# A change to a kernel

A Trainium2 kernel in Tile. Each change is traced through the code before it is run; then its result is given, and at the end why.

## The inputs

From the reference program:

~~~python
D_MODEL = 1024
BATCH = 1
SEQ = 2048
DEPTH = 1
N_GROUPS = 4
GROUP_WIDTH = D_MODEL // N_GROUPS
HEADS_PER_GROUP = 4
HEAD_DIM = GROUP_WIDTH // HEADS_PER_GROUP
DIFF_QK_DIM = HEAD_DIM // 2
D_FF = 4 * D_MODEL
CHUNK = 64
Q_BLOCK = 128
CONV_WIDTH = 4
NORM_EPS = 1e-6
IN_WIDTHS = (GROUP_WIDTH,) * 4 + (GROUP_WIDTH,) * 3 + (GROUP_WIDTH,) * 4 + (HEADS_PER_GROUP,) + (GROUP_WIDTH,) * 4 + (HEADS_PER_GROUP,) * 2
IN_COLS = 15 * GROUP_WIDTH + 3 * HEADS_PER_GROUP
kernel_name = "hybrid_parallel_groups_hgrn2_diff_fox_mlstm"
_drawn_inputs = setup_inputs
def setup_inputs(seed: int = 0) -> dict:
    key = jax.random.key(seed)
    ks = jax.random.split(key, 24)
    D, G, H, L = D_MODEL, GROUP_WIDTH, HEADS_PER_GROUP, DEPTH
    nrm = jax.random.normal
    f32 = jnp.float32
    return {
        "x": nrm(ks[0], (BATCH, SEQ, D), f32),
        "c": nrm(ks[1], (BATCH, D), f32),
        "w_ada": nrm(ks[2], (L, D, 6 * D), f32) * 0.5 * D ** -0.5,
        "b_ada": 0.01 * nrm(ks[3], (L, 6 * D), f32),
        "norm_mix_gain": 1.0 + 0.05 * nrm(ks[4], (L, D), f32),
        "norm_ff_gain": 1.0 + 0.05 * nrm(ks[5], (L, D), f32),
        "w_in": nrm(ks[6], (L, D, IN_COLS), f32) * D ** -0.5,
        "w_out": nrm(ks[7], (L, D, D), f32) * D ** -0.5,
        "hg_lb_logits": 0.5 * nrm(ks[8], (L, G), f32),
        "hg_norm_gain": 1.0 + 0.05 * nrm(ks[9], (L, HEAD_DIM), f32),
        "diff_qn_gain": 1.0 + 0.05 * nrm(ks[10], (L, DIFF_QK_DIM), f32),
        "diff_kn_gain": 1.0 + 0.05 * nrm(ks[11], (L, DIFF_QK_DIM), f32),
        "diff_lambda": 0.1 * nrm(ks[12], (L, 4, DIFF_QK_DIM), f32),
        "diff_sub_gain": 1.0 + 0.05 * nrm(ks[13], (L, HEAD_DIM), f32),
        "fox_qn_gain": 1.0 + 0.05 * nrm(ks[14], (L, HEAD_DIM), f32),
        "fox_kn_gain": 1.0 + 0.05 * nrm(ks[15], (L, HEAD_DIM), f32),
        "fox_f_bias": jnp.linspace(1.0, 4.0, H, dtype=f32)[None, :] + 0.01 * nrm(ks[16], (L, H), f32),
        "mlstm_conv": nrm(ks[17], (L, CONV_WIDTH, 2 * G), f32) * CONV_WIDTH ** -0.5,
        "mlstm_i_bias": 0.01 * nrm(ks[18], (L, H), f32),
        "mlstm_f_bias": jnp.linspace(3.0, 6.0, H, dtype=f32)[None, :] + 0.01 * nrm(ks[19], (L, H), f32),
        "w_ff1": nrm(ks[20], (L, D, D_FF), f32) * D ** -0.5,
        "w_ff2": nrm(ks[21], (L, D_FF, D), f32) * D_FF ** -0.5,
    }
def setup_inputs(seed=0):
    import zlib
    import numpy as np
    out = dict(_drawn_inputs(seed))
    spreads = {}
    factors = {'b_ada': 3.581,
     'norm_mix_gain': 4.061,
     'hg_norm_gain': 8.0,
     'diff_qn_gain': 8.0,
     'diff_kn_gain': 8.0,
     'diff_lambda': 5.894,
     'diff_sub_gain': 36.481,
     'fox_qn_gain': 21.798,
     'fox_kn_gain': 23.573,
     'mlstm_i_bias': 200.0,
     'norm_ff_gain': 8.0,
     'mlstm_conv': 3.647}
    for name, (base, spread) in spreads.items():
        noise = np.random.default_rng([zlib.crc32(name.encode()), seed]).standard_normal(out[name].shape)
        drawn = base * np.exp(spread * noise) if base else spread * noise
        out[name] = __import__('jax').numpy.asarray(drawn.astype(out[name].dtype))
    for name, factor in factors.items():
        out[name] = (out[name] * factor).astype(out[name].dtype)
    return out
~~~

## The kernel

This version passes the check below. Parts that the changes do not touch are left out, as marked.

~~~python
from collections import deque
from contextlib import ExitStack
import concourse.bass as bass
import concourse.tile as tile
from concourse import mybir
from concourse._compat import with_exitstack
from concourse.masks import make_identity
F32 = mybir.dt.float32
F32R = mybir.dt.float32r
BF16 = mybir.dt.bfloat16
U8 = mybir.dt.uint8
AF = mybir.ActivationFunctionType
ALU = mybir.AluOpType
AX = mybir.AxisListType
PSUM = bass.MemoryType.PSUM
DRAM = bass.MemoryType.DRAM
P = 128
S = 2048
D = 1024
KT = D // P
H = 4
G = 256
HD = 64
DQ = 32
DFF = 4096
CT = 512
NC = S // CT
TB = CT // P
EPS = 1e-6
BIG = 1e30
XMIN = -41.5
LAM_INIT = 0.2
SLOPES = [2.0 ** (-8.0 * (h + 1) / H) for h in range(H)]
O_HQ, O_HF, O_HI, O_HG = 0, 256, 512, 768
O_DQ, O_DK, O_DV = 1024, 1280, 1536
O_FQ, O_FK, O_FV, O_FG, O_FF = 1792, 2048, 2304, 2560, 2816
O_MQ, O_MK, O_MV, O_MO, O_MI = 2820, 3076, 3332, 3588, 3844
WCOLS = 268
class Slots:
    def __init__(self, tiles, name=""):
        self.tiles = list(tiles)
        self.free_ = deque(range(len(self.tiles)))
        self.name = name
        self.low = len(self.tiles)
    def get(self):
        if not self.free_:
            raise RuntimeError(f"no slot left in {self.name}")
        i = self.free_.popleft()
        self.low = min(self.low, len(self.free_))
        return i
    def put(self, *idx):
        self.free_.extend(idx)
    def __getitem__(self, i):
        return self.tiles[i]
@with_exitstack
def hybrid_block(ctx: ExitStack, tc: tile.TileContext, a: dict, out: bass.AP, dbg: dict):
    nc = tc.nc
    cnt = [0]
    def nm(s):
        cnt[0] += 1
        return f"{s}_{cnt[0]}"
    def f32(ap):
        return ap.bitcast(F32)
    nc.scalar.preload_act_table_set("natural_log_exp_and_others")
    cp = ctx.enter_context(tc.tile_pool(name="const", bufs=1))
    sm = ctx.enter_context(tc.tile_pool(name="small", bufs=2))
    wp = ctx.enter_context(tc.tile_pool(name="weights", bufs=1))
    dr = ctx.enter_context(tc.tile_pool(name="scratch", bufs=1, space=DRAM))
    pp = ctx.enter_context(tc.tile_pool(name="psum", bufs=1, space=PSUM))
    ap = ctx.enter_context(tc.tile_pool(name="arena", bufs=1))
    NFA, NFB, NLS, NST, KST = dbg.get("mem", (18, 18, 12, 4, 2))
    AR = ap.tile([P, (28 + NLS) * 512], F32R, name="AR")
    LW = NFA * 512 + NFB * 520
    AF_ = ap.tile([P, max(LW + NST * KST * WCOLS, 17408)], F32, name="AF")
    hTh = AR[:, 0:4096].rearrange("p (k t) -> p k t", k=KT)
    hTl = AR[:, 4096:8192].rearrange("p (k t) -> p k t", k=KT)
    def cutup(arena, w0, n, w):
        return Slots([arena[:, w0 + i * w:w0 + (i + 1) * w] for i in range(n)])
    LQ = 8192 + NLS * 512
    LS = cutup(AR, 8192, NLS, CT)
    QS = cutup(AR, LQ, 4, CT)
    TS = cutup(AR, LQ + 2048, 4, CT)
    KS = cutup(AR, LQ + 4096, 4, CT)
    FA = cutup(AF_, 0, NFA, CT)
    FB = cutup(AF_, NFA * 512, NFB, 520)
    raws = cutup(AF_, LW, NST, KST * WCOLS)
    tw = [LW - 4 * 520]
    def setup_tile(p, n):
        w = tw[0]
        tw[0] += n
        assert tw[0] <= LW
        return AF_[:p, w:w + n]
    banks = [pp.tile([P, 512], F32, name=f"bank{i}") for i in range(8)]
    rings = dbg.get("st", (2, 2, 1, 3, 0))
    psl = {}
    for tag, n, b in zip("STODR", rings, (sum(rings[:i]) for i in range(5))):
        psl[tag] = Slots(banks[b:b + n]) if n else psl["D"]
    psl["O"] = Slots([b[:, i * 256:(i + 1) * 256] for b in psl["O"].tiles for i in range(2)])
    def ps(tag):
        s = psl[tag]
        i = s.get()
        s.put(i)
        return s[i]
    def small(shape, tag, bufs=2, dtype=F32):
        return sm.tile(shape, dtype, tag=tag, name=nm(tag), bufs=bufs)
    ident = cp.tile([P, P], F32, name="ident")
    make_identity(nc, ident)
    identb = cp.tile([P, P], BF16, name="identb")
    nc.gpsimd.tensor_copy(identb, ident)
    ones = cp.tile([P, P], F32, name="ones")
    nc.vector.memset(ones, 1.0)
    rows1 = setup_tile(64, P)
    rows2 = setup_tile(32, P)
    cols = cp.tile([P, 96], F32, name="cols")
    R_C, R_G1, R_B, R_G2, R_FQ, R_FK, R_DQ, R_DK, R_SUB, R_HG, R_LB, R_CV = 0, 8, 16, 64, 72, 73, 74, 75, 76, 77, 78, 80
    def col(r):
        return cols[:, r:r + 1]
    nc.sync.dma_start(rows1[R_C:R_C + 8], a["c"].rearrange("o (r p) -> (o r) p", p=P))
    nc.sync.dma_start(rows1[R_G1:R_G1 + 8], a["norm_mix_gain"].rearrange("o (r p) -> (o r) p", p=P))
    nc.sync.dma_start(rows1[R_B:R_B + 48], a["b_ada"].rearrange("o (r p) -> (o r) p", p=P))
    pst = ps("R")
    nc.tensor.transpose(pst[:, :64], rows1, ident[:64, :64])
    nc.vector.tensor_copy(cols[:, 0:64], pst[:, :64])
    cact = cp.tile([P, KT], F32, name="cact")
    ce = setup_tile(P, KT)
    nc.scalar.activation(ce, cols[:, R_C:R_C + 8], AF.Exp, scale=-1.0)
    nc.vector.tensor_scalar_add(ce, ce, 1.0)
    nc.vector.reciprocal(ce, ce)
    nc.vector.tensor_mul(cact, cols[:, R_C:R_C + 8], ce)
    whi = Slots([wp.tile([P, KT, WCOLS], F32R, name=f"whi{i}") for i in range(2)])
    wlo = Slots([wp.tile([P, KT, WCOLS], F32R, name=f"wlo{i}") for i in range(2)])
    def ring(s):
        i = s.get()
        s.put(i)
        return s[i]
    def soon(key):
        return tc.high_priority(dbg.get("soon", {"b": 100}).get(key, 0))
    def split_w(r, h, l, e=None):
        if (e or dbg.get("hi", "act")) == "act":
            nc.scalar.activation(h, r, AF.Copy)
        else:
            nc.vector.tensor_copy(h, r)
        nc.gpsimd.tensor_tensor(l, r, f32(h), ALU.subtract)
    def load_w(pieces, n, stage=raws):
        h, l = ring(whi), ring(wlo)
        step = stage[0].shape[1] // n
        for k0 in range(0, KT, step):
            ks = slice(k0, k0 + step)
            r = ring(stage)[:, :step * n].rearrange("p (k n) -> p k n", k=step)
            for c0, src in pieces:
                w = src.shape[-1]
                nc.sync.dma_start(r[:, :, c0:c0 + w], src[k0 * P:(k0 + step) * P].rearrange("(k p) n -> p k n", p=P))
            split_w(r, h[:, ks, :n], l[:, ks, :n])
        return h, l
    w_in = a["w_in"][0]
    w_ada = a["w_ada"][0]
    mod = cp.tile([P, 48], F32, name="mod")
    cact32 = setup_tile(P, KT * 32).rearrange("p (k n) -> p k n", n=32)
    nc.vector.tensor_copy(cact32, cact.unsqueeze(2).broadcast_to([P, KT, 32]))
    sel = cp.tile([P, 1], F32, name="sel")
    nc.vector.tensor_reduce(sel, ident.rearrange("p (q n) -> p q n", n=32)[:, :, 0], AX.X, ALU.add)
    def ada_first(g):
        po = ps("S")
        for k in range(KT):
            t = ring(FA)
            (nc.sync, nc.scalar)[k % 2].dma_start(t, w_ada[k * P:(k + 1) * P, g * 512:(g + 1) * 512])
            q = k % 4
            nc.tensor.matmul(po[q * 32:(q + 1) * 32, :], cact32[:, k, :], t, start=(k < 4), stop=(k >= 4))
        r = ring(FA)
        nc.vector.tensor_copy(r, po)
        pm = ps("T")
        for j in range(4):
            nc.tensor.matmul(pm[:, j:j + 1], r[:, j * P:(j + 1) * P], sel, start=True, stop=True)
        nc.vector.tensor_add(mod[:, 4 * g:4 * g + 4], pm[:, 0:4], cols[:, R_B + 4 * g:R_B + 4 * g + 4])
    def ada(b, acc, raw):
        for u in range(4):
            r = raw[u % 2].rearrange("p (k n) -> p k n", k=2)
            nc.sync.dma_start(r, w_ada[u * 256:(u + 1) * 256, b * G:(b + 1) * G].rearrange("(k p) n -> p k n", p=P))
            for k in range(2):
                ck = cact[:, u * 2 + k:u * 2 + k + 1]
                if u == 0 and k == 0:
                    nc.vector.tensor_scalar_mul(acc, r[:, k], ck)
                else:
                    nc.vector.scalar_tensor_tensor(acc, r[:, k], ck, acc, ALU.mult, ALU.add)
        pm = ps("R")
        for j in range(2):
            nc.tensor.matmul(pm[:, j:j + 1], acc[:, j * P:(j + 1) * P], ones[:, 0:1], start=True, stop=True)
        nc.vector.tensor_add(mod[:, 2 * b:2 * b + 2], pm[:, 0:2], cols[:, R_B + 2 * b:R_B + 2 * b + 2])
    def mod_gain(dst, g, s, k0=0, k1=KT):
        nc.vector.tensor_scalar_add(dst[:, k0:k1], mod[:, s + k0:s + k1], 1.0)
        nc.vector.tensor_mul(dst[:, k0:k1], dst[:, k0:k1], cols[:, g + k0:g + k1])
    def newton(o, ss, inv_n, n):
        ms = small([P, 32], "nw_ms")[:, :n]
        nc.vector.tensor_scalar(ms, ss, inv_n, EPS, ALU.mult, ALU.add)
        y = small([P, 32], "nw_y")[:, :n]
        nc.scalar.activation(y, ms, AF.Ln)
        nc.scalar.activation(y, y, AF.Exp, scale=-0.5)
        t = small([P, 32], "nw_t")[:, :n]
        nc.vector.tensor_mul(t, y, y)
        nc.vector.scalar_tensor_tensor(t, t, -0.5, ms, ALU.mult, ALU.mult)
        nc.vector.scalar_tensor_tensor(o, t, 1.5, y, ALU.add, ALU.mult)
    def prep_load(c):
        xs = []
        for tb in range(TB):
            pair = [FB.get(), FB.get()]
            xs.append(pair)
            t0 = c * CT + tb * P
            for u in range(2):
                nc.sync.dma_start(FB[pair[u]][:, :512], a["x"][0, t0:t0 + P, u * 512:(u + 1) * 512])
        return xs
    def prep_norm(xs):
        ss = small([P, TB], "pss")
        for tb, pair in enumerate(xs):
            s2 = small([P, 2], "pss2", 4)
            for u in range(2):
                nc.scalar.activation(ring(KS), FB[pair[u]][:, :512], AF.Square, accum_out=s2[:, u:u + 1])
            nc.vector.tensor_add(ss[:, tb:tb + 1], s2[:, 0:1], s2[:, 1:2])
        r = small([P, TB], "prs")
        newton(r, ss, 1.0 / D, TB)
        for tb, pair in enumerate(xs):
            for u in range(2):
                x = FB[pair[u]][:, :512]
                nc.vector.tensor_scalar_mul(x, x, r[:, tb:tb + 1])
    ada_first(0)
    ada_first(2)
    x0 = prep_load(0)
    A1 = cp.tile([P, KT], F32, name="A1")
    A2 = cp.tile([P, KT], F32, name="A2")
    W0 = load_w([(0, w_in[:, O_FK:O_FK + G])], G)
    mod_gain(A1, R_G1, 8, 0, 4)
    ada_first(1)
    ada_first(3)
    mod_gain(A1, R_G1, 8, 4, 8)
    prep_norm(x0)
    def halves_d(n, rows):
        return [[dr.tile([rows, CT], F32, name=f"{n}{c}_{u}") for u in range(2)] for c in range(NC)]
    qA_d, kA_d = halves_d("qA", 2 * P), halves_d("kA", 2 * P)
    qB_d, kB_d = halves_d("qB", 2 * 66), halves_d("kB", 2 * 66)
    qD_d, kD_d = halves_d("qD", 4 * 97), halves_d("kD", 4 * 97)
    h2h_d = [[dr.tile([P, CT], F32, name=f"h2h{c}_{k}") for k in range(KT)] for c in range(NC)]
    h2l_d = [[dr.tile([P, CT], F32, name=f"h2l{c}_{k}") for k in range(KT)] for c in range(NC)]
    hh_d = [dr.tile([P, KT, CT], F32, name=f"hh{c}") for c in range(NC)]
    hl_d = [dr.tile([P, KT, CT], F32, name=f"hl{c}") for c in range(NC)]
    sg_d = [[dr.tile([P, CT], F32, name=f"sg{c}_{j}") for j in range(2)] for c in range(NC)]
    x1_d = [dr.tile([P, D], F32, name=f"x1_{t}") for t in range(S // P)]
    vF_d = [dr.tile([CT, H, P], F32, name=f"vF{c}") for c in range(NC)]
    vD_d = [dr.tile([CT, H, P], F32, name=f"vD{c}") for c in range(NC)]
    yh_d = [[dr.tile([P, CT], F32, name=f"yh{c}_{k}") for k in range(KT)] for c in range(NC)]
    yl_d = [[dr.tile([P, CT], F32, name=f"yl{c}_{k}") for k in range(KT)] for c in range(NC)]
    nc.sync.dma_start(rows2[0:8], a["norm_ff_gain"].rearrange("o (r p) -> (o r) p", p=P))
    for r, n, w in ((R_FQ, "fox_qn_gain", 64), (R_FK, "fox_kn_gain", 64), (R_DQ, "diff_qn_gain", 32),
                    (R_DK, "diff_kn_gain", 32), (R_SUB, "diff_sub_gain", 64), (R_HG, "hg_norm_gain", 64)):
        nc.sync.dma_start(rows2[r - 64:r - 63, :].rearrange("o (i w) -> o i w", w=w),
                          a[n].unsqueeze(1).broadcast_to([1, P // w, w]))
    nc.sync.dma_start(rows2[R_LB - 64:R_LB - 62], a["hg_lb_logits"].rearrange("o (r p) -> (o r) p", p=P))
    nc.sync.dma_start(rows2[R_CV - 64:R_CV - 48], a["mlstm_conv"].rearrange("o j (r p) -> (o j r) p", p=P))
    brow = setup_tile(1, 12)
    nc.sync.dma_start(brow[:, 0:4], a["fox_f_bias"])
    nc.sync.dma_start(brow[:, 4:8], a["mlstm_i_bias"])
    nc.sync.dma_start(brow[:, 8:12], a["mlstm_f_bias"])
    lrow = setup_tile(1, 4 * DQ).rearrange("o (u d) -> o u d", d=DQ)
    nc.sync.dma_start(lrow, a["diff_lambda"])
    pst = ps("T")
    nc.tensor.transpose(pst[:, :32], rows2, ident[:32, :32])
    nc.vector.tensor_copy(cols[:, 64:96], pst[:, :32])
    for r, n, w in ((R_FQ, 2, 64), (R_DQ, 2, 32)):
        perm = setup_tile(32, P)
        nc.vector.tensor_copy(perm.rearrange("p (w i) -> p i w", w=w), rows2.rearrange("p (i w) -> p i w", w=w))
        pst = ps("T")
        nc.tensor.transpose(pst[:, :32], perm, ident[:32, :32])
        nc.vector.tensor_copy(cols[:, r:r + n], pst[:, r - 64:r - 64 + n])
    lbt = setup_tile(P, 2)
    nc.vector.tensor_sub(lbt, cols[:, R_LB:R_LB + 2], cols[:, R_LB:R_LB + 2])
    lbe = setup_tile(P, 2)
    nc.scalar.activation(lbe, lbt, AF.Exp)
    lbp = setup_tile(P, 2)
    nc.vector.reciprocal(lbp, lbe)
    nc.vector.tensor_mul(lbp, lbp, lbe)
    lb = cp.tile([P, 2], F32, name="lb")
    nc.vector.tensor_sub(lb, lbp, lbp)
    omlb = cp.tile([P, 2], F32, name="omlb")
    nc.vector.tensor_scalar(omlb, lb, -1.0, 1.0, ALU.mult, ALU.add)
    nomlb = cp.tile([P, 2], F32, name="nomlb")
    nc.vector.tensor_scalar_mul(nomlb, omlb, -1.0)
    gfq = cp.tile([P, 1], F32, name="gfq")
    nc.vector.tensor_scalar_mul(gfq, col(R_FQ), HD ** -0.5)
    gdq = cp.tile([P, 1], F32, name="gdq")
    nc.vector.tensor_scalar_mul(gdq, col(R_DQ), DQ ** -0.5)
    gsub = cp.tile([P, 1], F32, name="gsub")
    nc.vector.tensor_scalar_mul(gsub, col(R_SUB), 1.0 - LAM_INIT)
    lpr = setup_tile(1, 2 * DQ).rearrange("o (u d) -> o u d", d=DQ)
    lr4 = lrow.rearrange("o (u w) d -> o u w d", w=2)
    nc.vector.tensor_tensor(lpr, lr4[:, :, 0, :], lr4[:, :, 1, :], ALU.mult)
    lse = setup_tile(1, 2)
    nc.vector.tensor_reduce(lse, lpr, AX.X, ALU.add)
    nc.scalar.activation(lse, lse, AF.Exp)
    brow2 = setup_tile(1, 14)
    nc.vector.tensor_copy(brow2[:, 0:12], brow)
    nc.vector.tensor_sub(brow2[:, 12:13], lse[:, 1:2], lse[:, 0:1])
    nc.vector.tensor_scalar_add(brow2[:, 12:13], brow2[:, 12:13], -LAM_INIT)
    nc.vector.memset(brow2[:, 13:14], 0.0)
    pst = ps("T")
    nc.tensor.matmul(pst[:, :14], ones[0:1, :], brow2, start=True, stop=True)
    bcs = cp.tile([P, 14], F32, name="bcs")
    nc.vector.tensor_copy(bcs, pst[:, :14])
    nlam = bcs[:, 12:13]
    triu = cp.tile([P, P], F32, name="triu")
    nc.gpsimd.affine_select(triu, ones, pattern=[[1, P]], compare_op=ALU.is_ge, fill=0.0, base=0,
                            channel_multiplier=-1)
    elast = cp.tile([P, P], F32, name="elast")
    nc.gpsimd.affine_select(elast, ones, pattern=[[0, P]], compare_op=ALU.is_ge, fill=0.0, base=-(P - 1),
                            channel_multiplier=1)
    bones = cp.tile([P, P], F32, name="bones")
    nc.vector.memset(bones, 0.0)
    nc.vector.memset(bones[0:64, 0:64], 1.0)
    nc.vector.memset(bones[64:128, 64:128], 1.0)
    zer = setup_tile(P, P)
    nc.vector.memset(zer, 0.0)
    tmpm = setup_tile(P, P)
    nc.gpsimd.affine_select(tmpm, zer, pattern=[[-1, P]], compare_op=ALU.is_ge, fill=-BIG, base=0,
                            channel_multiplier=1)
    maskn = cp.tile([P, P], BF16, name="maskn")
    nc.gpsimd.tensor_copy(maskn, tmpm)
    tmpm2 = setup_tile(P, P)
    nc.gpsimd.affine_select(tmpm2, zer, pattern=[[1, P]], compare_op=ALU.is_ge, fill=BIG, base=0,
                            channel_multiplier=-1)
    maskp = cp.tile([P, P], BF16, name="maskp")
    nc.gpsimd.tensor_copy(maskp, tmpm2)
    NR = H * TB
    blk = cp.tile([NR, TB], F32, name="blk")
    nc.vector.tensor_reduce(blk, ident[:NR, :NR].rearrange("p (h b) -> p b h", b=TB), AX.X, ALU.add)
    hsel = cp.tile([NR, H], F32, name="hsel")
    nc.vector.tensor_reduce(hsel, ident[:NR, :NR].rearrange("p (h b) -> p h b", b=TB), AX.X, ALU.add)
    lmask = {}
    lms = [setup_tile(P, 64) for _ in range(2)]
    lm1s = setup_tile(P, 64)
    nc.vector.memset(lm1s, 1.0)
    for m in (1, 2, 4, 8, 16):
        nb = P // (2 * m)
        t1, t2, t3 = (t.rearrange("p (b m) -> p b m", m=m) for t in (lm1s, *lms))
        nc.gpsimd.affine_select(t2, t1, pattern=[[-2 * m, nb], [0, m]], compare_op=ALU.is_ge, fill=0.0, base=0,
                                channel_multiplier=1)
        nc.gpsimd.affine_select(t3, t2, pattern=[[2 * m, nb], [0, m]], compare_op=ALU.is_ge, fill=0.0, base=m - 1,
                                channel_multiplier=-1)
        lm = cp.tile([P, 64], U8, name=f"lmask{m}")
        nc.gpsimd.tensor_copy(lm, lms[1])
        lmask[m] = lm
    def positions():
        for c in range(NC):
            pi_, pr = FA[0][0:1, :].bitcast(mybir.dt.int32), FA[1 + c % 2][0:1, :]
            nc.gpsimd.iota(pi_, pattern=[[1, CT]], base=c * CT, channel_multiplier=0)
            nc.vector.tensor_copy(pr, pi_)
            for u in range(2):
                nc.sync.dma_start(kD_d[c][u][384:388, :].rearrange("(o g) t -> o g t", o=1),
                                  pr.unsqueeze(1).broadcast_to([1, H, CT]))
        negr = AF_[0:1, 3 * 512:7 * 512]
        nc.vector.memset(negr, -1.0)
        slr = AF_[0:1, 7 * 512:15 * 512]
        for h in range(H):
            nc.vector.memset(slr[:, h * 1024:(h + 1) * 1024], SLOPES[h])
        for c in range(NC):
            for u in range(2):
                nc.sync.dma_start(qB_d[c][u][P:P + 4, :].rearrange("(o g) t -> o (g t)", o=1), negr)
                nc.sync.dma_start(qD_d[c][u][384:388, :].rearrange("(o g) t -> o (g t)", o=1),
                                  slr[:, u * 2048:(u + 1) * 2048])
    if True:
        cst, hst = [], []
        for j in range(2):
            cst.append(small([P, 65], f"cst{j}"))
            hst.append(small([P, HD], f"hst{j}"))
            nc.vector.memset(cst[j], 0.0)
            nc.vector.memset(hst[j], 0.0)
        halo = cp.tile([P, 4, 3], F32, name="halo")
        nc.vector.memset(halo, 0.0)
        fsum = cp.tile([H, 1], F32, name="fsum")
        nc.vector.memset(fsum, 0.0)
        mprev = small([P, H], "mprev", 3)
        nc.vector.memset(mprev, 0.0)
        mstate = [mprev]
        gz = [None] * NC
        def store_y(k, c, src, scale=None):
            hi, lo = ring(KS), ring(KS)
            if scale is None:
                nc.scalar.activation(hi, src, AF.Copy)
                nc.vector.tensor_sub(lo, src, f32(hi))
            else:
                nc.scalar.activation(hi, src, AF.Copy, scale=scale)
                nc.vector.scalar_tensor_tensor(lo, src, scale, f32(hi), ALU.mult, ALU.subtract)
            nc.sync.dma_start(yh_d[c][k], f32(hi))
            nc.sync.dma_start(yl_d[c][k], f32(lo))
            if "yT" in dbg:
                nc.sync.dma_start(dbg["yT"][k * P:(k + 1) * P, c * CT:(c + 1) * CT], f32(hi))
        def dense_cm(W, j):
            h, l = W
            o = ps("D")
            for k in range(KT):
                wh = h[:, k, j * P:(j + 1) * P]
                nc.tensor.matmul(o, wh, hTh[:, k, :], start=(k == 0), stop=False)
                nc.tensor.matmul(o, wh, hTl[:, k, :], start=False, stop=False)
                nc.tensor.matmul(o, l[:, k, j * P:(j + 1) * P], hTh[:, k, :], start=False, stop=(k == KT - 1))
            return o
        def dense_tm(W, tb, n, hT=(hTh, hTl)):
            h, l = W
            hTh, hTl = hT
            o = ps("D")
            t = slice(tb * P, (tb + 1) * P)
            for k in range(KT):
                nc.tensor.matmul(o[:, :n], hTh[:, k, t], h[:, k, :n], start=(k == 0), stop=False)
                nc.tensor.matmul(o[:, :n], hTh[:, k, t], l[:, k, :n], start=False, stop=False)
                nc.tensor.matmul(o[:, :n], hTl[:, k, t], h[:, k, :n], start=False, stop=(k == KT - 1))
            return o
        def win(c0, n=256):
            return load_w([(0, w_in[:, c0:c0 + n])], n)
        def sigmoid(o, x):
            if x.space == PSUM:
                nc.vector.tensor_scalar_max(o, x, XMIN)
            else:
                nc.gpsimd.tensor_scalar(o, x, BIG, XMIN, ALU.min, ALU.max)
            nc.scalar.activation(o, o, AF.Exp, scale=-1.0)
            nc.scalar.activation(o, o, AF.Ln, bias=1.0)
            nc.scalar.activation(o, o, AF.Exp, scale=-1.0)
        def logsig(o, x, n):
            e = small([P, n], f"lsg{n}")
            nc.vector.tensor_scalar_max(e, x, XMIN)
            nc.scalar.activation(e, e, AF.Exp, scale=-1.0)
            nc.scalar.activation(e, e, AF.Ln, bias=1.0)
            nc.vector.scalar_tensor_tensor(o, e, -1.0, x, ALU.mult, ALU.min)
        def tok(i, w):
            return FB[i][:, :TB * w].rearrange("p (b w) -> p b w", w=w)
        def rotate(xs, k, pt):
            o = ps(pt)
            for tb in range(TB):
                nc.tensor.transpose(o[:, tb * P:(tb + 1) * P], FB[xs[tb][k // 4]][:, (k % 4) * P:(k % 4 + 1) * P], ident)
            return o
        def modulate(o, hi, lo, g, sh):
            f = FB.get()
            with soon("b"):
                nc.scalar.activation(FB[f][:, :512], o, AF.Identity, scale=g, bias=sh)
            nc.vector.tensor_copy(hi, FB[f][:, :512])
            nc.gpsimd.tensor_tensor(lo, FB[f][:, :512], f32(hi), ALU.subtract)
            FB.put(f)
        def prep(c, xs):
            for k in range(KT):
                o = rotate(xs, k, "R" if c else "DDDSSTTD"[k])
                modulate(o, hTh[:, k, :], hTl[:, k, :], A1[:, k:k + 1], mod[:, k:k + 1])
                if k % 2 == 1:
                    yield
            for pair in xs:
                FB.put(*pair)
            for u in range(2):
                us = slice(u * 4, u * 4 + 4)
                nc.sync.dma_start(hh_d[c][:, us], f32(hTh[:, us]))
                nc.sync.dma_start(hl_d[c][:, us], f32(hTl[:, us]))
        def dense_norm(c0, gw, st, W=None):
            W = W or win(c0)
            ng = G // gw
            st["z"] = z = [FB.get(), FB.get()]
            st["ss"] = ss = small([P, TB, ng], f"qss{gw}")
            for tb in range(TB):
                o = dense_tm(W, tb, G)
                zz = FB[z[tb // 2]][:, (tb % 2) * G:(tb % 2 + 1) * G]
                with soon("b"):
                    nc.scalar.activation(zz, o[:, :G], AF.Copy)
                sq = FB.get()
                nc.scalar.activation(FB[sq][:, :G], zz, AF.Square)
                nc.vector.tensor_reduce(ss[:, tb, :], FB[sq][:, :G].rearrange("p (g w) -> p g w", w=gw), AX.X, ALU.add)
                FB.put(sq)
                yield
        def normed(st, gw, each):
            z, ss = st["z"], st["ss"]
            ng = G // gw
            hg = ng // 2
            r = small([P, TB, ng], f"qrs{gw}")
            newton(r.rearrange("p t g -> p (t g)"), ss.rearrange("p t g -> p (t g)"), 1.0 / gw, TB * ng)
            for u in range(2):
                g = slice(u * hg, (u + 1) * hg)
                zr = FB.get()
                for i in range(2):
                    zz = FB[z[i]][:, :CT].rearrange("p (b g w) -> p b g w", b=2, w=gw)[:, :, g, :]
                    nc.gpsimd.tensor_tensor(FB[zr][:, i * G:(i + 1) * G].rearrange("p (b w g) -> p b g w", b=2, w=gw), zz,
                                            r[:, 2 * i:2 * i + 2, g].unsqueeze(3).broadcast_to([P, 2, hg, gw]), ALU.mult)
                yield
                o = ps("R")
                for tb in range(TB):
                    nc.tensor.transpose(o[:, tb * P:(tb + 1) * P], tok(zr, P)[:, tb], ident)
                each(u, o)
                FB.put(zr)
                yield
            FB.put(*z)
        def split(o, gain):
            hi, lo = ring(KS), ring(KS)
            with soon("b"):
                nc.scalar.activation(hi, o, AF.Copy, scale=gain)
                nc.vector.scalar_tensor_tensor(lo, o, gain, f32(hi), ALU.mult, ALU.subtract)
            return f32(hi), f32(lo)
        def values(c, W, n, dst):
            for tb in range(TB):
                o = dense_tm(W, tb, n)
                v = ring(KS).rearrange("p (h w) -> p h w", h=H)
                src = o[:, :G].rearrange("p (h w) -> p h w", h=H)
                with soon("b"):
                    nc.scalar.activation(v[:, :, 0:HD], src, AF.Copy)
                    nc.vector.tensor_sub(v[:, :, HD:P], src, f32(v[:, :, 0:HD]))
                nc.sync.dma_start(dst[tb * P:(tb + 1) * P], f32(v))
                if n > G:
                    nc.vector.tensor_add(gz[c][:, tb, :], o[:, G:G + 12], bcs[:, 0:12])
                yield
        def load_tile(t, s):
            nc.sync.dma_start(f32(t)[:s.shape[0], :], s)
        def of_head(t, c, h, n):
            return t[c][h // n].rearrange("(q n) t -> q n t", n=n)[:, h % n, :]
        def load_head(c, srcs):
            res = []
            for cc in range(c + 1):
                row = []
                for kind, s in srcs(cc):
                    i = LS.get()
                    if kind == "v":
                        nc.sync.dma_start(f32(LS[i]).rearrange("p (b w) -> p b w", w=P),
                                          s.rearrange("(b p) w -> p b w", p=P))
                    else:
                        load_tile(LS[i], s)
                    row.append(i)
                res.append(row)
            return res
        def scores(mm, tbg, z):
            width = (tbg + 1) * P
            n = -(-width // CT)
            pl = []
            st = small([P, NC + 1], "att_m", 4)
            for p in range(n):
                w = min(CT, width - p * CT)
                o = ps("S")
                diag = p == n - 1
                for i, (lh, rh) in enumerate(mm):
                    nc.tensor.matmul(o[:, :w], lh, rh(p)[:, :w], start=(i == 0),
                                     stop=(i == len(mm) - 1 and not diag))
                if diag:
                    nc.tensor.matmul(o[:, w - P:w], identb, maskn, start=False, stop=True)
                e = FA.get()
                with soon("sc"):
                    nc.vector.tensor_scalar(FA[e][:, :w], o[:, :w], -1.0, 3.0e38, ALU.mult, ALU.min,
                                            accum_out=st[:, p:p + 1])
                pl.append((e, w))
            mx = st[:, 0:1]
            if n > 1:
                mx = st[:, NC:NC + 1]
                nc.vector.tensor_reduce(mx, st[:, 0:n], AX.X, ALU.min)
                sz = small([P, NC], "att_z", 4)
            for p, (e, w) in enumerate(pl):
                nc.scalar.activation(FA[e][:, :w], FA[e][:, :w], AF.Exp, scale=-1.0, bias=mx,
                                     accum_out=sz[:, p:p + 1] if n > 1 else z)
            if n > 1:
                nc.vector.tensor_reduce(z, sz[:, 0:n], AX.X, ALU.add)
            return pl
        def inverse(zc):
# ... lines 557 to 610 left out
        def fox_rot(c, dk, st):
            def each(u, o):
                hi, lo = split(o, col(R_FK) if dk else gfq)
                A, B = (kA_d, kB_d) if dk else (qA_d, qB_d)
                nc.sync.dma_start(A[c][u][0:P], hi)
                nc.sync.dma_start(A[c][u][P:2 * P], hi if dk else lo)
                nc.sync.dma_start(B[c][u][0:P], lo if dk else hi)
            yield from normed(st, HD, each)
        def fox_values(c):
            gz[c] = small([P, TB, 12], "gz", NC)
            W = load_w([(0, w_in[:, O_FV:O_FV + G]), (G, w_in[:, O_FF:O_FF + 4]), (G + 4, w_in[:, O_MI:O_MI + 8])], 268)
            yield from values(c, W, 268, vF_d[c])
# ... lines 623 to 643 left out
        def fox_gate(c):
            W = win(O_FG)
            for j in range(2):
                sg = FB.get()
                sigmoid(FB[sg][:, :CT], dense_cm(W, j))
                nc.sync.dma_start(sg_d[c][j], FB[sg][:, :CT])
                FB.put(sg)
                yield
        def fox_attn(c):
            oT = [FA.get(), FA.get()]
            zc = small([P, H * TB], "att_zc", 3)
            for h in range(H):
# ... lines 656 to 660 left out
                for j2 in range(2):
                    J = 2 * c + j2
# ... lines 663 to 685 left out
        def diff_rot(c, dk, st):
            def each(u, o):
                hi, lo = split(o, col(R_DK) if dk else gdq)
                d = (kD_d if dk else qD_d)[c][u]
                for i, part in enumerate((hi, hi, lo) if dk else (hi, lo, hi)):
                    nc.sync.dma_start(d[i * P:(i + 1) * P], part)
            yield from normed(st, DQ, each)
        def diff_attn(c):
            oT = [FA.get(), FA.get()]
            zc = small([P, H * TB], "att_zc", 3)
            for h in range(H):
                q = [QS.get(), QS.get()]
                load_tile(QS[q[0]], of_head(qD_d, c, 2 * h, 4))
                load_tile(QS[q[1]], of_head(qD_d, c, 2 * h + 1, 4))
                kv = load_head(c, lambda cc: (("k", of_head(kD_d, cc, 2 * h, 4)), ("k", of_head(kD_d, cc, 2 * h + 1, 4)),
                                              ("v", vD_d[cc][:, h, :])))
                for j2 in range(2):
                    J = 2 * c + j2
# ... lines 704 to 755 left out
        def new_state(state, pc, w, dec):
            sl = FB.get()
            res = [state[0]]
            for tb in range(TB):
                new = FB[sl][:, tb * w:(tb + 1) * w] if tb < TB - 1 else small([P, w], state[1])
                nc.vector.scalar_tensor_tensor(new, res[tb], dec[:, tb:tb + 1], pc[:, tb * w:(tb + 1) * w], ALU.mult,
                                               ALU.add)
                res.append(new)
            return res, sl
        def outer(l, r, w):
            pc = ps("R")
            for tb in range(TB):
                for e in range(2):
                    b = e * HD
                    nc.tensor.matmul(pc[b:b + HD, tb * w:(tb + 1) * w], FB[l][:, tb * P + b:tb * P + b + HD], r(tb)[:, e],
                                     start=True, stop=True)
            return pc
        def win2(c0, c1):
            return load_w([(0, w_in[:, c0:c0 + P]), (P, w_in[:, c1:c1 + P])], G)
# ... lines 775 to 821 left out
        def mlstm_dense(c, j, st):
            W = win2(O_MQ + j * P, O_MK + j * P)
# ... lines 824 to 835 left out
            W = win2(O_MV + j * P, O_MO + j * P)
# ... lines 837 to 881 left out
            def vd(tb):
                return tok(vv, 130)[:, tb].rearrange("p (h w) -> p h w", w=65)
# ... lines 884 to 941 left out
        def hgrn_dense(c, j, st):
            W = win2(O_HF + j * P, O_HQ + j * P)
# ... lines 944 to 950 left out
            W = win2(O_HI + j * P, O_HG + j * P)
# ... lines 952 to 958 left out
        def hgrn(c, j, st):
# ... lines 960 to 1002 left out
                def halves(i, how="p (c b w m) -> p w c b m"):
                    x = FB[i][:, :CT].rearrange(how, w=2, m=m, b=nb)
                    return x[:, 0], x[:, 1]
# ... lines 1006 to 1015 left out
            for ms in ((1, 2), (4, 8), (16, 32), (64,)):
# ... lines 1017 to 1020 left out
                for m, pe in zip(ms, pes):
                    for e in range(2):
                        A = tok(at[e], P)
# ... lines 1024 to 1037 left out
            def vt(tb):
                return tok(vv, P)[:, tb].rearrange("p (h w) -> p h w", w=HD)
# ... lines 1040 to 1071 left out
        def gate_rows(s, dst):
            for u in range(2):
                dg = FB.get()
                o = ps("R")
                for k in range(4):
                    d = FB[dg][:, k * P:(k + 1) * P]
                    nc.vector.tensor_scalar_mul(d, ident, mod[:, s + 4 * u + k:s + 4 * u + k + 1])
                    nc.tensor.matmul(o[:, k * P:(k + 1) * P], ones, d, start=True, stop=True)
                nc.scalar.activation(dst[u], o, AF.Copy)
                FB.put(dg)
        def w_out_dense(c, st, u):
            if u == 0:
                if attn_done[0] == NC:
                    hts.reverse()
                st["h"] = hts[0]
# ... lines 1087 to 1099 left out
            for n in range(2):
                W = load_w([(0, a["w_out"][0][:, u * 512 + n * G:u * 512 + (n + 1) * G])], G)
# ... lines 1102 to 1113 left out
        def second_norm(c, st):
# ... lines 1115 to 1124 left out
            for pair in xs:
                FB.put(*pair)
        qkv_done = [[False, False] for _ in range(NC)]
        attn_done = [0]
        SH2 = 24
        hts = [(hTh, hTl), tuple(AR[:, 8192 + 4096 * i:12288 + 4096 * i].rearrange("p (k t) -> p k t", k=KT)
                                 for i in range(2))]
        def weave(*gens):
            gens = [[g, n, 0.0] for g, n in gens if g is not None]
            while gens:
                e = min(gens, key=lambda e: e[2])
                try:
                    next(e[0])
                except StopIteration:
                    gens.remove(e)
                    continue
                e[2] += 1 / e[1]
                yield
        def then(gen, what):
            yield from gen
            what()
        def with_ada(gen, n):
            for i, _ in enumerate(gen):
                if 2 <= i < 2 + n:
                    b = next(ada_blocks, None)
                    if b is not None:
                        f = [FB.get() for _ in range(3)]
                        ada(b, FB[f[0]][:, :G], [FB[q][:, :512] for q in f[1:]])
                        FB.put(*f)
                yield
        ada_blocks = iter(range(8, 24))
        left = []
        def strand_b():
            rest = None
            xs = x0
            for c in range(NC):
                yield from weave((prep(c, xs), 4), (rest, 4))
                fk, fq, dk, dq = {}, {}, {}, {}
# ... lines 1163 to 1170 left out
                yield from weave((values(c, win(O_DV), G, vD_d[c]), 4), (diff_rot(c, True, dk), 4))
                if c + 1 < NC:
                    xs = prep_load(c + 1)
                yield from dense_norm(O_DQ, DQ, dq)
                if c + 1 < NC:
                    prep_norm(xs)
                rest = then(diff_rot(c, False, dq), lambda c=c: qkv_done[c].__setitem__(1, True))
            w, nrest = 0, 4
            for c in range(NC):
                for u in range(4):
                    us = slice(u * 2, u * 2 + 2)
                    nc.sync.dma_start(f32(hTh[:, us]), hh_d[c][:, us])
                    nc.sync.dma_start(f32(hTl[:, us]), hl_d[c][:, us])
                for dense, tail, j in ((mlstm_dense, mlstm, 0), (mlstm_dense, mlstm, 1), (hgrn_dense, hgrn, 0),
# ... lines 1185 to 1187 left out
                    rest, nrest = with_ada(tail(c, j, st), 2), 8 if tail is mlstm else 8
                while w < attn_done[0] and w < c or c == NC - 1 and w < NC:
                    while attn_done[0] <= w:
                        yield "wait"
# ... lines 1192 to 1197 left out
        def strand_a():
            for c in range(NC):
                while not qkv_done[c][0]:
                    yield "wait"
                yield from fox_attn(c)
                while not qkv_done[c][1]:
                    yield "wait"
                yield from diff_attn(c)
                attn_done[0] = c + 1
# ... lines 1207 to 1228 left out
    HT = S // 2
    HB = HT // P
# ... lines 1231 to 1240 left out
    X = Slots([AF_[:, 6144 + 1024 * i:7168 + 1024 * i] for i in range(3)])
    acc = AF_[:, 9216:9216 + HB * D].rearrange("p (t n) -> p t n", n=D)
    NB = DFF // G
    ring1 = Slots(banks[5:8])
    ring2 = Slots(banks[0:5])
    def v2(t):
        return t.rearrange("p k n -> p (k n)")[:, :2 * D].rearrange("p (k n) -> p k n", k=2)
    def load_w2(b):
        h, l = ring(whi), ring(wlo)
        for u in range(2):
            r = ring(stage)
            nc.sync.dma_start(r, a["w_ff2"][0][b * G + u * P:b * G + (u + 1) * P, :])
            split_w(r, v2(h)[:, u], v2(l)[:, u])
        return v2(h), v2(l)
# ... lines 1255 to 1322 left out
_INS = ["x", "c", "w_ada", "b_ada", "norm_mix_gain", "norm_ff_gain", "w_in", "w_out", "hg_lb_logits", "hg_norm_gain",
        "diff_qn_gain", "diff_kn_gain", "diff_lambda", "diff_sub_gain", "fox_qn_gain", "fox_kn_gain", "fox_f_bias",
        "mlstm_conv", "mlstm_i_bias", "mlstm_f_bias", "w_ff1", "w_ff2"]
def kernel(**inputs):
# ... lines 1327 to 1331 left out
    for n in _INS:
        v = np.ascontiguousarray(inputs[n])
        arrays[f"in_{n}"] = v
        args[n] = nc.dram_tensor(f"in_{n}", v.shape, mybir.dt.from_np(v.dtype), kind="ExternalInput").ap()
    out = nc.dram_tensor("out_0", (1, S, D), F32, kind="ExternalOutput").ap()
# ... lines 1337 to 1341 left out
~~~

## The check

Each version is built for the chip and then run in the instruction-level simulator with its race detector on. The run must end, and the outputs must be finite and agree with the reference within bounds. A version can fail by a data race, a semaphore race, a deadlock, NaN or inf, wrong values, a read of memory that it has not written, or a refusal by the build. The simulator fills memory that was never written with NaN and refuses most reads of bytes that still belong to an earlier tile. Tile gives a tile its slot at its first write; tiles of one tag take their slots in the order in which the code first writes them, while other ready work may be reordered; a deadlock over slots is found when the kernel is built. The race detector takes semaphore waits and drains, with what follows from them, as order. Queue order serves between TensorE's matmuls and transposes, except in the row-tile case below; on another engine it does not order a compute instruction's write after an earlier compute instruction's read, whatever the distance. It also counts as data races, when nothing orders them, two engines on one PSUM bank and 32-partition quadrant, reads included; two matmuls from different row tiles of one tiling mode into one bank and quadrant; and two Pool instructions in which different Q7 cores both read or both write the same 16 partitions, the cores being counted from each operand's start partition. A wait on an engine's compute instruction covers its earlier compute instructions. Most reads of SBUF or PSUM bytes last written under another tensor's name are refused, padding included.

## Change 1, to the kernel above

~~~diff
--- before.py
+++ after.py
@@ -22,6 +22,7 @@
 G = 256
 HD = 64
 DQ = 32
+DR = 112
 DFF = 4096
 CT = 512
 NC = S // CT
@@ -236,7 +237,7 @@
         return [[dr.tile([rows, CT], F32, name=f"{n}{c}_{u}") for u in range(2)] for c in range(NC)]
     qA_d, kA_d = halves_d("qA", 2 * P), halves_d("kA", 2 * P)
     qB_d, kB_d = halves_d("qB", 2 * 66), halves_d("kB", 2 * 66)
-    qD_d, kD_d = halves_d("qD", 4 * 97), halves_d("kD", 4 * 97)
+    qD_d, kD_d = halves_d("qD", 4 * DR), halves_d("kD", 4 * DR)
     h2h_d = [[dr.tile([P, CT], F32, name=f"h2h{c}_{k}") for k in range(KT)] for c in range(NC)]
     h2l_d = [[dr.tile([P, CT], F32, name=f"h2l{c}_{k}") for k in range(KT)] for c in range(NC)]
     hh_d = [dr.tile([P, KT, CT], F32, name=f"hh{c}") for c in range(NC)]
~~~

### Trace

1. The diff, hunk by hunk.
   - Hunk 1 adds `DR = 112`, a module constant.
   - Hunk 2 makes each DRAM scratch tile of `qD_d` and `kD_d` `[4 * 112, CT]` = [448, 512] instead of [388, 512]. There are NC = 4 chunks with two halves each, so 16 tiles. No SBUF shape, PSUM bank, semaphore or pool tag is edited directly.

2. Name and arithmetic. Is `DR` shadowing anything? The scratch pool is lower-case `dr` and the memory type is `DRAM`, so `DR` stands alone. Growth is 60 rows x 2048 bytes = 120 KiB per tile and 1.9 MiB in all, in HBM of 24 GiB. Space closes.

3. Writers of rows 0 to 383. `diff_rot` runs `nc.sync.dma_start(d[i * P:(i + 1) * P], part)` for i = 0, 1, 2, giving rows 0-127, 128-255 and 256-383. The absolute indices do not depend on the allocated height, so these are unchanged.

4. Writers of rows 384 to 387. `positions` writes `kD_d[c][u][384:388, :]` with token positions and `qD_d[c][u][384:388, :]` with slopes. For c = 0, c = 1, c = 2 and c = 3, and u = 0 and 1, the range is the same four rows. The rows written total 388.

5. Does the head mapping survive the new height? `of_head` is `t[c][h // n].rearrange("(q n) t -> q n t", n=n)[:, h % n, :]` with n = 4. Row q*4 + h % 4 holds element q of the head. Here n is given and q is inferred, so the stride stays 4. Head element 0 is still row 0 + h % 4, and element 96 is still row 384 + h % 4. Contents of q = 0..96 are right, which rules out a shuffled layout.

6. What does the inferred q become? Before, 388 / 4 = 97. Now it is 448 / 4 = 112. For `2 * h` = 0: tile half 0, rows 0, 4, ..., 384, then 388, 392, ..., 444. For `2 * h + 1` = 3: rows 3, ..., 387, then 391, ..., 447. For index 7 (the last): half 1, rows 3, ..., 447. Each view carries 15 rows past the old end.

7. Readers. `diff_attn` calls `load_tile(QS[q[0]], of_head(qD_d, c, 2 * h, 4))`, likewise for `q[1]`, and `load_head` takes kind `"k"` with `of_head(kD_d, cc, ...)`. `load_tile` issues `nc.sync.dma_start(f32(t)[:s.shape[0], :], s)`. `s.shape[0]` is 112, so the source spans all 112 rows and the destination is partitions 0-111. Both shapes agree, and 112 is below 128, so the DMA is legal in form. By the Trainium skill's DMA page, the engine count follows the slowest dimension's divisor up to 16: 97 gives 1 and 112 gives 16. That explains the choice of number.

8. Ordering of the wider load. The wider destination covers partitions 97-111 of a slot in `QS` or `LS`, inside the same arena slices that full-height loads such as values already use. The DMA's completion count of 16 covers all engines, and Tile tracks the wider access. No unguarded pair appears here.

9. Who writes rows 388-447 of each tile before the first load? The search covers `diff_rot` (0-383) and `positions` (384-387). No memset and no other printed line names `qD_d` or `kD_d` as a destination. The tiles are fresh DRAM scratch under their own names, so no earlier data lies there. The first `load_tile` in `diff_attn(0)`, h = 0, therefore reads rows 388, 392, ..., 444, which nothing has written.

10. Do those bytes matter if the matmul contracts only 97 partitions? The operand slices of the diff scores are in left-out lines of `diff_attn`, so their height is unknown. If it is 97, the NaN fill stops in partitions 97-111 of the slot. If it follows the loaded height, scores turn NaN. Either case comes after the DMA itself, and the check lists a read of memory not written as a failure on its own.

11. The other tiles of `halves_d`. `qA_d` and `qB_d` keep their heights. `of_head` with n = 2 on 132 rows still gives 66. Values in `vD_d` are untouched.

12. Weighing. The layout of valid rows, space, shapes and ordering hold. One fault stands on every schedule: each q and k load of the diff group reads 15 DRAM rows without a writer, first in chunk 0. A NaN further on would be a later sign of the same thing. A pass would need the simulator to copy the fill silently and the matmuls to stop at row 97. The forecast is a refused or flagged read of never-written memory.

Verdict before the run: it reads memory that it has not written, or goes out of bounds (chance of passing: 20 in 100).

### Result

The version produced NaN or inf.

~~~text
NonfiniteError: kD0_0_300 has 7680 nan elements, 13.392857142857142%
~~~

## Trying a fix

Step 9 found it: in the message, `kD0_0` is chunk 0, half 0, and 7680 is 15 x 512, 13.39 percent of 112 x 512. The repair must fill rows 388-447 of `kD_d` and `qD_d`; `positions` already writes the rows just before.

~~~diff
--- before.py
+++ after.py
@@ -355,4 +355,6 @@
                 nc.sync.dma_start(kD_d[c][u][384:388, :].rearrange("(o g) t -> o g t", o=1),
                                   pr.unsqueeze(1).broadcast_to([1, H, CT]))
+        padz = FA[15][0:4 * DR - 388, :]
+        nc.vector.memset(padz, 0.0)
         negr = AF_[0:1, 3 * 512:7 * 512]
         nc.vector.memset(negr, -1.0)
@@ -362,4 +364,6 @@
         for c in range(NC):
             for u in range(2):
+                nc.sync.dma_start(kD_d[c][u][388:4 * DR, :], padz)
+                nc.sync.dma_start(qD_d[c][u][388:4 * DR, :], padz)
                 nc.sync.dma_start(qB_d[c][u][P:P + 4, :].rearrange("(o g) t -> o (g t)", o=1), negr)
                 nc.sync.dma_start(qD_d[c][u][384:388, :].rearrange("(o g) t -> o (g t)", o=1),
~~~

All 16 tiles get 60 rows of zeros, so each 112-row load reads written memory, and zero products leave scores unchanged whatever height the matmuls take. `FA[15]` lies past `slr`, which ends at 15 * 512, and inside the 18 slots, so no space is added. The risk is the left-out call of `positions`: if attention already held slot 15, values would break, but its earlier slots carry the same risk. Chance of passing: 90 in 100.

The patched version passed the check.

The run confirms that zeros in rows 388 to 447 clear the message; the patched version was not run on a chip. The patch cures the fault and keeps the 112-row loads, at the price of 16 more DMAs. Loading only 97 rows in `diff_attn` would also mend it but give up the change. The call of `positions` lies in left-out lines, so only the run speaks for slot 15 being free there. The two new DMA lines were not tested apart.

## Why change 1 failed

The check's fill rule decides: memory never written holds NaN, and a DMA that reads it is caught, whatever the matmuls use later. Before the change, 4 * 97 = 388 rows was exactly the height that `diff_rot` and `positions` write, so the views of `of_head` held no unwritten row.

Whether a chip would be harmed is unclear, since the operand heights in `diff_attn` are not printed: cut at 97 rows, the stray rows are dead; at 112, leftover HBM bytes would enter the scores. In the first case the zeros of the patch serve only the check; in the second they keep those bytes out.

The trace in hindsight. The forecast was right. Step 9 decided it, by setting the writers' 388 rows against the 112-row views of step 6. The result labels the same unwritten read as NaN.

Step 7's "That explains the choice of number" is a guess at intent. Step 8's claim about full-height loads is printed for `LS`, through the values in `load_head`, but rests on left-out lines for `QS`. Step 10 left the matmul height open, and neither the message, which names a DRAM tile, nor the pass of the patched version settles it, since zeros are harmless at either height. The message does settle step 12's doubt whether the fill would be copied silently.

To carry over. When a scratch tensor grows and its readers infer their extent from its shape while its writers use fixed row indices, count the rows written against the rows each derived view loads.
